# A change to a kernel

A Trainium2 kernel in raw Bass. Each change is traced through the code before it is run; then its result is given, and at the end why.

## The inputs

From the reference program:

~~~python
D_MODEL = 1024
BATCH = 1
SEQ = 256
DEPTH = 1
N_META = 16
BLOCK = 128
PAD_FRONT = BLOCK - N_META
N_HEADS = 8
QK_NOPE = 64
QK_ROPE = 32
V_DIM = 64
Q_LORA = 256
KV_LORA = 128
ROPE_THETA = 10000.0
ATTN_SCALE = (QK_NOPE + QK_ROPE) ** -0.5
ATTN_WIDTH = N_HEADS * V_DIM
CONV_DIM = 512
CONV_GROUPS = 8
CONV_W = 3
MIX_WIDTH = ATTN_WIDTH + CONV_DIM
IN_COLS = Q_LORA + KV_LORA + QK_ROPE + 3 * CONV_DIM
SPLITS = [Q_LORA, Q_LORA + KV_LORA, Q_LORA + KV_LORA + QK_ROPE,
          Q_LORA + KV_LORA + QK_ROPE + CONV_DIM, Q_LORA + KV_LORA + QK_ROPE + 2 * CONV_DIM]
N_GROUPS = 4
EXPERTS_PER_GROUP = 8
N_EXPERTS = N_GROUPS * EXPERTS_PER_GROUP
TOP_K = 2
D_FF = 256
EPS = 1e-6
NEG_INF = -1e30
POOL_WIDTH = 512
POOL_WINDOWS = (2, 4, 8, 16)
N_POOL_GROUPS = len(POOL_WINDOWS)
POOL_GROUP = POOL_WIDTH // N_POOL_GROUPS
N_Q_HEADS = 8
N_KV_HEADS = 2
HEAD_DIM = 64
Q_GROUP = N_Q_HEADS // N_KV_HEADS
Q_WIDTH = N_Q_HEADS * HEAD_DIM
KV_WIDTH = N_KV_HEADS * HEAD_DIM
def setup_inputs(seed=0):
    out = dict(first_inputs(seed))
    for name, value in second_inputs(seed + 1).items():
        if name != "x":
            out[name + "_2"] = value
    return out
def setup_inputs(seed=0):
    import zlib
    import numpy as np
    out = dict(_drawn_inputs(seed))
    spreads = {}
    factors = {'b_group_router': 4.423,
     'b_expert_router': 2.716,
     'norm_mix_2': 3.51,
     'pool_scale_2': 4.219,
     'sink_2': 64.0,
     'norm_ffn_2': 8.0}
    for name, (base, spread) in spreads.items():
        noise = np.random.default_rng([zlib.crc32(name.encode()), seed]).standard_normal(out[name].shape)
        drawn = base * np.exp(spread * noise) if base else spread * noise
        out[name] = __import__('jax').numpy.asarray(drawn.astype(out[name].dtype))
    for name, factor in factors.items():
        out[name] = (out[name] * factor).astype(out[name].dtype)
    return out
~~~

## The kernel

This version passes the check below. Parts that the changes do not touch are left out, as marked.

~~~python
from contextlib import ExitStack
import concourse.bass as bass
from concourse import mybir
F32 = mybir.dt.float32
F32R = mybir.dt.float32r
I32 = mybir.dt.int32
ALU = mybir.AluOpType
ACT = mybir.ActivationFunctionType
AX = mybir.AxisListType
P = 128
D = 1024
DT = D // P
TOK = 256
NT = TOK // P
META = 16
COLS = META + TOK
EPS = 1e-6
BIG = 1e30
HEADS = 8
NOPE, ROPE, VD = 64, 32, 64
QKD = NOPE + ROPE
QL, KVL = 256, 128
ZA = QL + KVL + ROPE
# ... lines 24 to 34 left out
PAD = 8
# ... lines 36 to 38 left out
SLOTS = 8
SLOT = 2048
# ... lines 41 to 48 left out
MOE_AT = B1 - 3
SHARED_GROUP = 2
SHARED_AT = MOE_AT + SHARED_GROUP * MOE_GROUP
ASIDE, ASIDE_WORK = 7, 5
# ... lines 53 to 55 left out
C_ID = 0
C_FREQ = C_ID + P
C_POS = C_FREQ + ROPE // 2
C_NHALF = C_POS + 1
C_FIRST = C_NHALF + 1
# ... lines 61 to 68 left out
CN = C_QS + CT
V_GMIX = 0
V_GQ = V_GMIX + DT
# ... lines 72 to 74 left out
V_GCONV = V_GATT + CT
V_GFFN = V_GCONV + CT
V_GMIX2 = V_GFFN + DT
V_GFFN2 = V_GMIX2 + DT
V_PSC = V_GFFN2 + DT
V_RB = V_PSC + 4
# ... lines 81 to 83 left out
VN = V_PG + 4 * P
# ... lines 85 to 90 left out
def two_blocks(nc, x, meta, consts, small, gains, positions, stream, out):
    ctx = ExitStack()
    with ctx:
# ... lines 94 to 97 left out
        ring = sb("ring", [P, SLOTS, SLOT])
        ring_r = nc.alloc_sbuf_tensor_at("ring_r", [P, SLOTS, SLOT], F32R, offset=nc.sbuf_base - 4 * SLOTS * SLOT)
        h = sb("h", [P, NT, D])
        cst = sb("cst", [P, CN])
        vec = sb("vec", [P, VN])
# ... lines 103 to 123 left out
        def cut(*shape, dt=F32):
            n = 1
            for s in shape:
                n *= s
            a = (work if dt is F32 else work_r)[:, top[0]:top[0] + n]
            top[0] += n
            assert top[0] <= WORK, top
            if len(shape) == 2:
                return a.rearrange("p (a b) -> p a b", b=shape[1])
            return a
        ps = ctx.enter_context(nc.psum_tensor("ps", [P, 8, 512], F32))
        ident = cst[:, C_ID:C_ID + P]
# ... lines 136 to 138 left out
        def scol(n):
            a = top_stat[0]
            top_stat[0] += n
            return stat[:, a:a + n]
        top_stat = [0]
        xn = cut(NT + 1, D)
        zt_at = top[0]
        zt = cut(NT + 1, ZA)
# ... lines 147 to 151 left out
        cmix = work[:, cmix_at:cmix_at + 2 * NT * 512].rearrange("p (a b) -> p a b", b=512)
        ckvT = cut(COLS)
        qT = cut(HEADS, TOK)
        kT = cut(HEADS, COLS)
        v1 = cut(NT + 1, 3 * VD * HEADS // 2)
        mrg = cut(CT, TOK)
        gct = cut(2, COLS)
        u_t = cut(COLS)
# ... lines 160 to 165 stand in the diff
        pm1 = work[:, zt_at:zt_at + 3 * 384].rearrange("p (a b) -> p a b", b=384)
        pt1 = work[:, zt_at + 3 * 384:zt_at + 5 * 384].rearrange("p (a b) -> p a b", b=384)
        gmix = work[:, cmix_at:cmix_at + NT * D].rearrange("p (a b) -> p a b", b=D)
        mix = work[:, cmix_at - NT * D:cmix_at].rearrange("p (a b) -> p a b", b=D)
# ... lines 170 to 172 left out
        mixb = xg.rearrange("p a b -> p (a b)").rearrange("p (a b) -> p a b", b=D)
# ... lines 174 to 212 left out
        ssx, msx, rsx = scol(3), scol(3), scol(3)
        ssz, msz, rsz = scol(5), scol(5), scol(5)
        nmx, psum_, rinv = scol(16), scol(16), scol(16)
        msm, rsm = scol(4), scol(4)
        ssa, msa, rsa = scol(2), scol(2), scol(2)
        ssb, msb, rsb = scol(2), scol(2), scol(2)
        ssc, msc, rsc = scol(2), scol(2), scol(2)
        ssd, msd, rsd = scol(2), scol(2), scol(2)
        ssc2, msc2, ssd2, msd2 = scol(2), scol(2), scol(2), scol(2)
        sse, mse, rse = scol(2), scol(2), scol(2)
        ssf, msf, rsf = scol(2), scol(2), scol(2)
# ... lines 224 to 229 stand in the diff
        full2 = [sem(f"slot2_full{i}") for i in range(SLOTS)]
        used, split_used = sem("slots_used"), sem("split_used")
        names = """init ss_done rs_done xn_done turn_ps turn_act turn_dve z_ps z_sb rz_done zn_done kr_done
            conv_ps gc_sb conv_done convg_done mrg_high t3_ps c_sb kr_sb q_ps q_sb kn_ps kn_sb v_ps v_sb qr_done
            qt_ps qt_act qt_dve s_ps pad_done cu_done nm_done e_done p_done pt_ps pt_sb o_ps sq_done ssm_ps msm_done
            rsm_done mix_ps mix_done h1_done xh_done xl_done hst_ps hst_sb lg_ps route_a route_b route_c route_d
            chosen_done rank_ps rounds_done sgu_ps ssg_done hs_done cms_done gmix_done gmoe_done dve_step pool_step sin_in tab_done
# ... lines 237 to 256 left out
        def slot_ready(eng, n):
            if is_aside(n):
                eng.wait_ge(full2[aside_number(n)], 16)
            else:
                eng.wait_ge(full[ring_number(n) % SLOTS], 16 * (ring_number(n) // SLOTS + 1))
        def count2(n):
            return 16 * (n // SLOTS + 1 + (1 if n % SLOTS < ASIDE else 0))
        def split_slot(k):
            if k < SPLIT1:
                n = k if k < Q_SLOT else k + 2
                return n % SLOTS, full[n % SLOTS], 16 * (n // SLOTS + 1)
            n = k - SPLIT1
            return place2(n), full2[n % SLOTS], count2(n)
        def split_high(act, k):
            for half in range(2):
                split_high_half(act, k, half)
        def split_high_half(act, k, half):
            place, came, count = split_slot(k)
            if half == 0:
                if k >= HIGHS:
                    act.wait_ge(split_used, k - HIGHS + 1)
                act.wait_ge(came, count)
            a = slice(half * D, (half + 1) * D)
            act.activation(w_hi[k % HIGHS][:, a], ring[:, place, a], ACT.Copy).then_inc(s["whi_done"], 1)
        def split_low_half(dve, k, half):
            dve.wait_ge(s["whi_done"], 2 * k + half + 1)
            a = slice(half * D, (half + 1) * D)
            place = split_slot(k)[0]
            dve.tensor_tensor(ring_r[:, place, a], ring[:, place, a], w_hi[k % HIGHS][:, a].bitcast(F32), ALU.subtract
                              ).then_inc(s["wlo_done"], 1)
        def split_pair(k):
            return w_hi[k % HIGHS], ring_r[:, split_slot(k)[0], :]
        def split_low(dve, k):
            for half in range(2):
                split_low_half(dve, k, half)
        def entry_at(n):
            if n < MOE_AT or n >= SHARED_AT + 3:
# ... lines 294 to 299 left out
        def conv_bank(m, kind):
            return ((3, 4, 5), (7, 7, 3), (5, 2, 5), (2, 5, 2))[m][kind]
# ... lines 302 to 309 left out
        def attention_out(act, hp):
            act.wait_ge(s["o_ps"], 4 * (hp + 1))
            act.activation(mrg_hi[:, hp, :], ps[:, 6 + hp % 2, 0:TOK], ACT.Copy, scale=vec[:, V_GATT + hp:V_GATT + hp + 1])
            act.activation(sq[:, hp, :], ps[:, 6 + hp % 2, 0:TOK], ACT.Square).then_inc(s["sq_done"], 1)
        def attention_low(dve, hp):
            dve.wait_ge(s["sq_done"], CT + hp + 1)
            dve.scalar_tensor_tensor(mrg_lo[:, hp, :], ps[:, 6 + hp % 2, 0:TOK], vec[:, V_GATT + hp:V_GATT + hp + 1],
                                     mrg_hi[:, hp, :].bitcast(F32), ALU.mult, ALU.subtract).then_inc(s["att_low"], 1)
        def attention2_out(act, hp):
            act.wait_ge(s["o2_ps"], 4 * (hp + 1))
            act.activation(at_hi[:, hp, :], ps[:, 6 + hp % 2, 0:TOK], ACT.Copy).then_inc(s["o2_sb"], 1)
# ... lines 321 to 324 left out
        def gate_out(act, m):
            act.wait_ge(s["g_ps"], m + 1)
            act.activation(gate[:, m, :], ps[:, m % 2, :], ACT.Copy).then_inc(s["g_sb"], 1)
# ... lines 328 to 330 left out
            return [n for n in range(at + 2, after + 2) if n < B2 + FFN_SLOTS]
        def ffn_slot(m):
            return B2 + m if m < 2 else B2 + 2 + 3 * ((m - 2) // 2) + m % 2
        TILES = [(0, META, 0), (1, P, META), (2, P, META + P)]
# ... lines 335 to 346 stand in the diff
                    if n == odd[0]:
                        sp.wait_ge(s["o_ps"], 2 * HEADS)
                        sp.wait_ge(s["convg_done"], CT)
                    if n == odd[ASIDE_WORK]:
                        sp.wait_ge(s["mix_ps"], 2 * NT)
                    sp.dma_start(home(n), stream[entry_at(n)]).then_inc(full2[aside_number(n)], 16)
                    continue
                gone = ring_entry(ring_number(n) - SLOTS)
                if 0 <= gone < Q_SLOT:
                    sp.wait_ge(split_used, gone + 1)
                elif Q_SLOT + 2 <= gone < SPLIT1 + 2:
                    sp.wait_ge(split_used, gone - 2 + 1)
                elif gone >= 0:
                    sp.wait_ge(used, gone + 1)
                sp.dma_start(home(n), stream[entry_at(n)]).then_inc(full[ring_number(n) % SLOTS], 16)
            sp.wait_ge(s["rounds_done"], 1)
            rounds = sp.value_load(rounds_i[0:1, 0:1], min_val=1, max_val=ROUNDS)
            with sp.Fori(LOOPED, rounds * GROUPS) as it:
                g = sp.snap(it % GROUPS)
                for k in range(MOE_GROUP):
                    n = B1 + MOE_GROUP + k
                    sp.wait_ge(used, it * MOE_GROUP + (B1 + k - SLOTS + 1))
                    sp.dma_start(home(n), stream[bass.ds(g * MOE_GROUP + B1 + k, 1)].rearrange("a p f -> p (a f)")
                                 ).then_inc(full[ring_number(n) % SLOTS], 16)
            for n in range(B2 + FFN_SLOTS):
                if n < SLOTS:
                    sp.wait_ge(used, rounds * (GROUPS * MOE_GROUP) + (B1 + n - SLOTS + 1))
                else:
                    sp.wait_ge(split_used, SPLIT1 + n - SLOTS + 1)
                sp.dma_start(ring[:, place2(n), :], stream[B1 + GROUPS * MOE_GROUP + n]
                             ).then_inc(full2[n % SLOTS], 16)
            for i in range(NT):
                for n in range(2):
                    sp.wait_ge(s["y_done"], 2 * i + n + 1)
                    sp.dma_start(out[i * P:(i + 1) * P, n * 512:(n + 1) * 512], xn2[:, i, n * 512:(n + 1) * 512]
                                 ).then_inc(out_st, 16)
            sp.wait_ge(out_st, 16 * 2 * NT)
        @block.scalar
# ... lines 385 to 422 stand in the diff
            split_high(act, 4)
            conv_gate(0)
            split_high(act, 5)
            act.wait_ge(s["t3_ps"], 1)
            for f in range(QL // P):
                act.activation(cqT[:, f, :], ps[:, 1, f * TOK:(f + 1) * TOK], ACT.Copy,
                               scale=vec[:, V_GQ + f:V_GQ + f + 1]).then_inc(s["c_sb"], 1)
            act.wait_ge(s["t3_ps"], 2)
            act.activation(ckvT, ps[:, 2, 0:COLS], ACT.Copy, scale=vec[:, V_GKV:V_GKV + 1]).then_inc(s["c_sb"], 1)
            act.wait_ge(s["t3_ps"], 3)
            act.activation(kT[NOPE:QKD, :, :], ps[NOPE:QKD, 0, 0:COLS].unsqueeze(1).to_broadcast([ROPE, HEADS, COLS]),
                           ACT.Copy).then_inc(s["kr_sb"], 1)
# ... lines 435 to 437 left out
            for i in range(NT):
                act.wait_ge(s["q_ps"], i + 1)
                act.activation(qtok[:, i, :], two_banks(4 + 2 * i)[:, 0:HEADS * QKD], ACT.Copy).then_inc(s["q_sb"], 1)
            act.wait_ge(s["pad_done"], 1)
# ... lines 442 to 446 left out
            for hp in range(0, HEADS // 2, 2):
                act.wait_ge(s["qt_ps"], hp + 1)
                act.activation(qT[0:QKD, 2 * hp:2 * hp + 2, :], ps[0:QKD, qt_bank(hp), :].rearrange("p (a b) -> p a b", b=TOK),
                               ACT.Copy).then_inc(s["qt_act"], 1)
            split_high(act, 7)
            def beside(u):
# ... lines 453 to 463 left out
                if u == 7:
                    act.wait_ge(s["conv_ps"], 3 * CT)
                    conv_square(3)
                    for m in range(CT):
                        act.activation(mrg_hi[:, CT + m, :], mrg[:, m, :], ACT.Copy,
                                       scale=vec[:, V_GCONV + m:V_GCONV + m + 1]).then_inc(s["mrg_high"], 1)
# ... lines 470 to 476 left out
            for u in range(2 * HEADS + 1):
                if u < 2 * HEADS:
                    nk = META + P if u % 2 == 0 else COLS
                    act.wait_ge(s["nm_done"], u + 1)
                    act.activation(pm1[:, u % 3, 0:nk], pm1[:, u % 3, 0:nk], ACT.Exp, bias=nmx[:, u:u + 1], scale=-1.0,
                                   accum_out=psum_[:, u:u + 1]).then_inc(s["e_done"], 1)
                if u:
                    w = u - 1
                    if w == 0:
                        act.wait_ge(s["pad_done"], 2)
# ... lines 487 to 489 left out
                    act.activation(pt1[0:META, w % 2, full_k:full_k + P], ps[0:META, 3 + w % 2, full_k:full_k + P],
                                   ACT.Copy).then_inc(s["pt_sb"], 1)
                    if FILL <= w < FILL + 4 * NT and (w - FILL) % 2:
                        j = (w - FILL) // 2
                        act.wait_ge(s["cm_ps"], j + 1)
                        act.activation(cmix[:, j, :], ps[:, share_bank(j), :], ACT.Copy).then_inc(s["cm_sb"], 1)
                beside(u)
            attention_out(act, CT - 1)
            for i in range(NT):
                act.wait_ge(s["mix_done"], 2 * i + 2)
                act.activation(two_banks(2 * i), mix[:, i, :], ACT.Square, accum_out=ssa[:, i:i + 1]).then_inc(s["ss_done"], 1)
            for i in range(NT):
                act.wait_ge(s["h1_done"], 2 * i + 2)
                act.activation(two_banks(2 * i), h[:, i, :], ACT.Square, accum_out=ssb[:, i:i + 1]).then_inc(s["ss_done"], 1)
                if i == 0:
                    act.wait_ge(s["turn_ps"], 8 + 2)
                    for t in range(DT // 2):
                        act.activation(tT[:, t, 0:P], ps[:, 4, t * P:(t + 1) * P], ACT.Copy,
                                       scale=vec[:, V_GFFN + t:V_GFFN + t + 1]).then_inc(s["turn_act"], 1)
            act.dma_start(gain[:], gains[:, 1, :]).then_inc(gain_in, 16)
            for i in range(NT):
                act.wait_ge(s["rs_done"], 3 + i + 1)
                act.activation(xh[:, i, :], h[:, i, :], ACT.Copy, scale=rsb[:, i:i + 1]).then_inc(s["xh_done"], 1)
# ... lines 513 to 521 left out
            def moe_group(it):
                for t in (0, 1, 4, 5):
                    act.wait_ge(s["xg_ps"], it * (DT // 2) + (t // 2 + 1))
                    act.activation(xg[:, t, :], ps[:, gather_bank(t), (t % 2) * TOK:(t % 2 + 1) * TOK], ACT.Copy,
                                   scale=vec[:, V_GFFN + t:V_GFFN + t + 1]).then_inc(s["xg_act"], 1)
                for p in range(PAIRS):
# ... lines 528 to 532 left out
                    for n in range(2):
                        act.wait_ge(s["y_ps"], it * (2 * PAIRS) + (2 * p + n + 1))
                        act.activation(yh[:, n * 512:(n + 1) * 512], ps[:, 6 + n, :], ACT.Copy,
                                       scale=wsl[:, p:p + 1]).then_inc(s["yh_done"], 1)
# ... lines 537 to 554 left out
            for i in range(NT):
                for n, sums in enumerate((ssd, ssd2)):
                    act.wait_ge(s["h2_done"], 2 * i + n + 1)
                    act.activation(xn2[:, i, column_half(n)], h[:, i, column_half(n)], ACT.Square, accum_out=sums[:, i:i + 1]
                                   ).then_inc(s["ss_done"], 1)
            split_high_half(act, SPLIT1, 1)
            act.dma_start(gain[:], gains[:, 2, :]).then_inc(gain_in, 16)
            for t in range(DT):
                act.wait_ge(s["turn_ps"], 16 + t + 1)
                act.activation(u_hi[:, t, :], ps[:, t, 0:TOK], ACT.Copy,
# ... lines 565 to 571 stand in the diff
                if c % 2:
                    split_high(act, SPLIT1 + 2 + c // 2)
            for c in range(CT):
                act.wait_ge(s["q2_ps"], c + 1)
                act.activation(q2T[:, c, :], ps[:, 4 + c, 0:TOK], ACT.Copy, scale=cst[:, C_QS + c:C_QS + c + 1]).then_inc(s["q2_sb"], 1)
                if c % 2:
                    split_high(act, SPLIT1 + 4 + c // 2)
# ... lines 579 to 592 left out
            for u in range(2 * HEADS + 1):
                if u < 2 * HEADS:
                    hd = u // 2
                    act.wait_ge(s["nm2_done"], u + 1)
                    act.activation(pm2[:, u % 3, :], pm2[:, u % 3, :], ACT.Exp, bias=nmx[:, u:u + 1], scale=-1.0,
                                   accum_out=psum_[:, u:u + 1])
                    act.activation(esink[:, u:u + 1], vec[:, V_SINK + hd:V_SINK + hd + 1], ACT.Exp,
                                   bias=nmx[:, u:u + 1]).then_inc(s["e2_done"], 1)
                if u:
                    w = u - 1
                    act.wait_ge(s["pt2_ps"], w + 1)
                    act.activation(pt2[:, w % 2, :], ps[:, 4 + w % 2, 0:TOK], ACT.Copy).then_inc(s["pt2_sb"], 1)
# ... lines 605 to 611 left out
            for m in range(4):
                act.wait_ge(s["yp_ps"], m + 1)
                act.activation(yp_hi[:, m, :], ps[:, (4, 5, 0, 1)[m], 0:TOK], ACT.Copy,
                               scale=vec[:, V_PSC + m:V_PSC + m + 1]).then_inc(s["yp_sb"], 1)
# ... lines 616 to 618 left out
            for m in range(DT):
# ... lines 620 to 622 left out
                act.activation(mg_hi[:, m, :], gate[:, m, 0:TOK], ACT.Copy).then_inc(s["mg_high"], 1)
            for n in range(20, B2 + 2):
                split_high(act, SPLIT1 + n)
            for i in range(NT):
                act.wait_ge(s["h3_done"], i + 1)
                act.activation(xn2[:, i, :], h[:, i, :], ACT.Square, accum_out=sse[:, i:i + 1]).then_inc(s["ss_done"], 1)
            for t in range(DT):
                act.wait_ge(s["turn_ps"], 24 + t + 1)
                act.activation(u_hi[:, t, :], ps[:, t, 0:TOK], ACT.Copy,
                               scale=vec[:, V_GFFN2 + t:V_GFFN2 + t + 1]).then_inc(s["turn_act"], 1)
            for m in range(F2T):
# ... lines 634 to 636 left out
                act.activation(fh_hi[:, m % 4, :], fh[:, m % 4, :], ACT.Copy).then_inc(s["fh_high"], 1)
                for n in ffn_splits(m):
                    split_high(act, SPLIT1 + n)
            for i in range(NT):
                act.wait_ge(s["h4_done"], i + 1)
                act.activation(xn2[:, i, :], h[:, i, :], ACT.Square, accum_out=ssf[:, i:i + 1]).then_inc(s["ss_done"], 1)
        @block.gpsimd
        def _(pool):
            steps = [0]
            def rstd(ss, ms, rs, n, done):
                pool.tensor_scalar(ms, ss, 1.0 / n, EPS, ALU.mult, ALU.add).then_inc(s["pool_step"], 1)
                steps[0] += 1
                pool.wait_ge(s["pool_step"], steps[0])
# ... lines 650 to 658 stand in the diff
            pool.wait_ge(s["z_sb"], 3)
            pool.tensor_scalar(msz[:, 0:3], ssz[:, 0:3], 1.0 / KVL, EPS, ALU.mult, ALU.add).then_inc(s["pool_step"], 1)
            pool.tensor_scalar(msz[:, 3:5], ssz[:, 3:5], 1.0 / QL, EPS, ALU.mult, ALU.add).then_inc(s["pool_step"], 1)
            steps[0] += 2
            pool.wait_ge(s["pool_step"], steps[0])
# ... lines 664 to 666 left out
            pool.memset(pm1[:, :, COLS:3 * P], 0.0).then_inc(s["pool_step"], 1)
            steps[0] += 1
            pool.wait_ge(s["pool_step"], steps[0])
            pool.memset(pt1[:, 0, P:2 * P], 0.0).then_inc(s["pool_step"], 1)
            steps[0] += 1
            pool.wait_ge(s["pool_step"], steps[0])
            pool.memset(pt1[:, 1, 2 * P:3 * P], 0.0).then_inc(s["pad_done"], 1)
# ... lines 674 to 685 left out
            pool.wait_ge(s["msm_done"], 1)
            power(msm, rsm).then_inc(s["rsm_done"], 1)
            for k, (ss, ms, rs) in enumerate(((ssa, msa, rsa), (ssb, msb, rsb))):
                for i in range(NT):
                    pool.wait_ge(s["ss_done"], 1 + NT * k + i + 1)
                    rstd(ss[:, i:i + 1], ms[:, i:i + 1], rs[:, i:i + 1], D, s["rs_done"])
# ... lines 692 to 698 stand in the diff
                steps[0] += 1
            def rstd_halves(count, ss, ms, ms2, rs):
                pool.wait_ge(s["ss_done"], count)
                pool.wait_ge(s["pool_step"], steps[0])
                pool.tensor_scalar(ms2, ss, 1.0 / D, ms, ALU.mult, ALU.add).then_inc(s["pool_step"], 1)
                steps[0] += 1
                pool.wait_ge(s["pool_step"], steps[0])
                power(ms2, rs).then_inc(s["rs_done"], 1)
# ... lines 707 to 714 left out
            for c, w in enumerate(POOL_WINDOWS):
                pool.wait_ge(s["z2_sb"], c + 1)
                src, half, k, wide = zp[:, c, :], 1, 0, TOK + 2 * PAD
                while half < w:
                    back, ahead = (1, 0) if half == 1 else (half // 2, half // 2)
                    lo, hi = half, wide - half + 1
                    pool.tensor_tensor(win[:, k % 2, lo:hi], src[:, lo - back:hi - back],
                                       src[:, lo + ahead:hi + ahead], ALU.add).then_inc(s["pool_step"], 1)
                    steps[0] += 1
                    pool.wait_ge(s["pool_step"], steps[0])
                    src, half, k = win[:, k % 2, :], 2 * half, k + 1
                pool.tensor_tensor(dp[:, c, :], src[:, PAD:PAD + TOK], cst[:, C_CNT + c * TOK:C_CNT + (c + 1) * TOK],
                                   ALU.mult).then_inc(s["pool_step"], 1)
                steps[0] += 1
                pool.wait_ge(s["pool_step"], steps[0])
                pool.tensor_tensor(dp[:, c, :], dp[:, c, :], zp[:, c, PAD:PAD + TOK], ALU.subtract).then_inc(s["dp_done"], 1)
# ... lines 731 to 735 left out
        def _(dve):
            steps = [0]
            def link(ins):
                ins.then_inc(s["dve_step"], 1)
                steps[0] += 1
                dve.wait_ge(s["dve_step"], steps[0])
            def halves(a, w):
                return a.rearrange("p (a b) -> p a b", b=w)
# ... lines 744 to 752 stand in the diff
            link(dve.tensor_scalar(posf[:, 1:3], posf[:, 1:3], float(META), None, ALU.add))
            NR = ROPE // 2
            ang, kk, red, co, ab = (tabs[:, j, :] for j in (2, 3, 4, 5, 6))
            link(dve.tensor_tensor(halves(ang, NR), cst[:, C_FREQ:C_FREQ + NR].unsqueeze(1).to_broadcast([P, 3, NR]),
                                   posf.unsqueeze(2).to_broadcast([P, 3, NR]), ALU.mult))
            link(dve.tensor_scalar(kk, ang, 1.0 / TWO_PI, ROUND_MAGIC, ALU.mult, ALU.add))
            link(dve.tensor_scalar(kk, kk, -ROUND_MAGIC, None, ALU.add))
            link(dve.scalar_tensor_tensor(red, kk, -PI_1, ang, ALU.mult, ALU.add))
            link(dve.scalar_tensor_tensor(red, kk, -PI_2, red, ALU.mult, ALU.add))
            link(dve.scalar_tensor_tensor(red, kk, -PI_3, red, ALU.mult, ALU.add))
# ... lines 763 to 780 stand in the diff
                dve.tensor_tensor(b, x2, sin, ALU.mult)
                dve.tensor_tensor(c, x2, cos, ALU.mult)
                link(dve.tensor_tensor(d, x1, sin, ALU.mult))
                dve.tensor_tensor(o1, a, b, ALU.subtract)
                return dve.tensor_tensor(o2, c, d, ALU.add)
            dve.wait_ge(s["z_sb"], 3)
            dve.wait_ge(s["tab_done"], 1)
            z0 = QL + KVL
            rope(zt[:, :, z0:z0 + NR], zt[:, :, z0 + NR:z0 + ROPE], halves(tabs[:, 0, :], NR), halves(tabs[:, 1, :], NR),
                 kr[:, :, NOPE:NOPE + NR], kr[:, :, NOPE + NR:QKD],
                 [halves(rt[:, j, 0:3 * NR], NR) for j in range(4)]).then_inc(s["kr_done"], 1)
            dve.wait_ge(s["rz_done"], 1)
            for i in range(NT + 1):
                last = dve.tensor_scalar(zt[:, i, QL:z0], zt[:, i, QL:z0], rsz[:, i:i + 1], None, ALU.mult)
                if i:
                    last = dve.tensor_scalar(zt[:, i, 0:QL], zt[:, i, 0:QL], rsz[:, 2 + i:3 + i], None, ALU.mult)
            last.then_inc(s["zn_done"], 1)
# ... lines 798 to 809 stand in the diff
                                  ).then_inc(s["conv_done"], 1)
            conv_taps(0)
            split_low(dve, 4)
            conv_gated(0)
            split_low(dve, 5)
# ... lines 815 to 837 left out
            def beside(u):
# ... lines 839 to 853 left out
                if u == 8:
                    for m in range(CT):
                        dve.wait_ge(s["mrg_high"], m + 1)
                        dve.scalar_tensor_tensor(mrg_lo[:, CT + m, :], mrg[:, m, :], vec[:, V_GCONV + m:V_GCONV + m + 1],
                                                 mrg_hi[:, CT + m, :].bitcast(F32), ALU.mult, ALU.subtract
                                                 ).then_inc(s["convg_done"], 1)
                if u in (9, 11, 15):
# ... lines 861 to 867 stand in the diff
                    dve.wait_ge(s["s_ps"], u + 1)
                    dve.tensor_tensor_reduce(pm1[:, u % 3, 0:nk], ps[:, u % 2, 0:nk], mask[:, COLS - nk:COLS], -ATTN_SCALE,
                                             BIG, ALU.add, ALU.min, nmx[:, u:u + 1]).then_inc(s["nm_done"], 1)
                if u:
                    w = u - 1
                    nk = META + P if w % 2 == 0 else COLS
                    dve.wait_ge(s["e_done"], w + 1)
                    link(dve.reciprocal(rinv[:, w:w + 1], psum_[:, w:w + 1]))
                    dve.tensor_scalar(pm1[:, w % 3, 0:nk], pm1[:, w % 3, 0:nk], rinv[:, w:w + 1], None, ALU.mult
                                      ).then_inc(s["p_done"], 1)
# ... lines 878 to 888 stand in the diff
                    dve.wait_ge(s["mix_ps"], j + 1)
                    dve.wait_ge(s["cms_done"], j + 1)
                    dve.scalar_tensor_tensor(mix[:, i, n * 512:(n + 1) * 512], ps[:, j, :], rsm[:, 2 * i:2 * i + 1],
                                             cmix[:, j, :], ALU.mult, ALU.add).then_inc(s["mix_done"], 1)
# ... lines 893 to 895 left out
            def added(i):
                dve.wait_ge(s["rs_done"], 1 + i + 1)
# ... lines 898 to 909 left out
            for k in range(1, 2 * NT):
                i, t = k // 2, DT // 2 * (k % 2)
                dve.wait_ge(s["turn_ps"], 8 + 2 * (k + 1))
                dve.tensor_tensor(tT[:, t:t + DT // 2, i * P:(i + 1) * P], halves(ps[:, 4 + k, :], P),
                                  vec[:, V_GFFN + t:V_GFFN + t + DT // 2].unsqueeze(2).to_broadcast([P, DT // 2, P]),
                                  ALU.mult).then_inc(s["turn_dve"], 1)
# ... lines 916 to 929 left out
            for i in range(NT):
                dve.wait_ge(s["lg_ps"], i + 1)
                dve.wait_ge(s["rs_done"], 3 + i + 1)
# ... lines 933 to 937 left out
            dve.tensor_tensor(rt_(1, GROUPS), gl, wide(gmax, GROUPS), ALU.subtract).then_inc(s["route_a"], 1)
# ... lines 939 to 946 left out
            dve.tensor_tensor(rt_(12, 1), m2, m1, ALU.subtract).then_inc(s["route_c"], 1)
            dve.tensor_tensor(chosen, h1, h2, ALU.add).then_inc(s["chosen_done"], 1)
            def low_rows(i):
                dve.wait_ge(s["xh_done"], i + 1)
                dve.scalar_tensor_tensor(xl[:, i, :], h[:, i, :], rsb[:, i:i + 1], xh[:, i, :].bitcast(F32),
                                         ALU.mult, ALU.subtract).then_inc(s["xl_done"], 1)
# ... lines 953 to 1041 left out
            for i in range(NT):
                dve.wait_ge(s["rs_done"], 5 + i + 1)
# ... lines 1044 to 1049 left out
            dve.wait_ge(s["rs_done"], 7 + 1)
            dve.tensor_scalar(xn2[:, 0, :], h[:, 0, :], rsd[:, 0:1], None, ALU.mult).then_inc(s["xn_done"], 1)
            dve.wait_ge(s["rs_done"], 7 + 2)
            for n in range(2):
                a = column_half(n)
                dve.tensor_scalar(xn2[:, 1, a], h[:, 1, a], rsd[:, 1:2], None, ALU.mult).then_inc(s["xn_done"], 1)
            for t in range(DT):
                dve.wait_ge(s["turn_act"], 12 + t + 1)
                dve.scalar_tensor_tensor(u_lo[:, t, :], ps[:, t, 0:TOK], vec[:, V_GMIX2 + t:V_GMIX2 + t + 1],
                                         u_hi[:, t, :].bitcast(F32), ALU.mult, ALU.subtract).then_inc(s["turn_dve"], 1)
# ... lines 1060 to 1082 left out
            for m in range(4):
                dve.wait_ge(s["yp_sb"], m + 1)
                dve.scalar_tensor_tensor(yp_lo[:, m, :], ps[:, (4, 5, 0, 1)[m], 0:TOK], vec[:, V_PSC + m:V_PSC + m + 1],
                                         yp_hi[:, m, :].bitcast(F32), ALU.mult, ALU.subtract).then_inc(s["yp_low"], 1)
# ... lines 1087 to 1103 left out
            for i in range(NT):
                dve.wait_ge(s["rs_done"], 9 + i + 1)
                dve.tensor_scalar(xn2[:, i, :], h[:, i, :], rse[:, i:i + 1], None, ALU.mult).then_inc(s["xn_done"], 1)
            for t in range(DT):
                dve.wait_ge(s["turn_act"], 20 + t + 1)
                dve.scalar_tensor_tensor(u_lo[:, t, :], ps[:, t, 0:TOK], vec[:, V_GFFN2 + t:V_GFFN2 + t + 1],
                                         u_hi[:, t, :].bitcast(F32), ALU.mult, ALU.subtract).then_inc(s["turn_dve"], 1)
# ... lines 1111 to 1123 left out
            for i in range(NT):
                dve.wait_ge(s["rs_done"], 11 + i + 1)
# ... lines 1126 to 1130 left out
        def _(pe):
            def mm(o, lhsT, rhs, start, stop, **kw):
                return pe.matmul(o, lhsT, rhs, start=start, stop=stop, **kw)
            def turn(o, a, rows=P):
                return pe.transpose(o, a, ident[0:rows, 0:rows])
            def split_ready(k, half):
                pe.wait_ge(s["wlo_done"], 2 * k + half + 1)
# ... lines 1138 to 1142 left out
            def chunk(o, k, half, acts, frees=0, turned_from=None, bank=0):
                split_ready(k, half)
                for t in range(DT):
                    if turned_from is not None:
                        pe.wait_ge(s["turn_dve"], turned_from + max(t, bank) + 1)
                    c = half * D + t * P
                    begin, last = triple(o, [w[:, c:c + P] for w in split_pair(k)], [a[:, t] for a in acts],
                                         t == 0, t == DT - 1)
                    if t == 0 and frees:
                        begin.then_inc(split_used, frees)
                return last
            def idle_products(o, lhsT, rhs, n):
# ... lines 1155 to 1168 stand in the diff
                for i, m, c in TILES:
                    q0 = 0 if i else QL
                    w = [a[:, (t % 4) * ZA + q0:(t % 4 + 1) * ZA] for a in split_pair(t // 4)]
                    begin, last = triple(ps[0:m, i, q0:ZA], [x[:, t, c:c + m] for x in (x_hi, x_lo)], w, t == 0, t == DT - 1)
                    if t == 4 and i == 0:
                        begin.then_inc(split_used, 1)
                    if t == DT - 1:
# ... lines 1176 to 1186 stand in the diff
                for i in range(NT):
                    last = turn(ps[:, 1, f * TOK + i * P:f * TOK + (i + 1) * P], zt[:, 1 + i, f * P:(f + 1) * P])
            last.then_inc(s["t3_ps"], 1)
            for i, m, c in TILES:
                last = turn(ps[:, 2, c:c + m], zt[0:m, i, QL:QL + KVL], m)
            last.then_inc(s["t3_ps"], 1)
            pe.wait_ge(s["kr_done"], 1)
            for i, m, c in TILES:
# ... lines 1195 to 1200 left out
            for hp in range(HEADS // 2):
                if hp == 2:
                    pe.wait_ge(s["kr_sb"], 1)
                if hp == 3:
                    pe.wait_ge(s["gc_sb"], 1)
                mm(ps[:, kn_bank(hp), 0:COLS], wkv[:, hp * P:(hp + 1) * P], ckvT, True, True).then_inc(s["kn_ps"], 1)
            slot_ready(pe, Q_SLOT)
            for i in range(NT):
                if i:
                    pe.wait_ge(s["gc_sb"], 2)
# ... lines 1211 to 1237 left out
            pe.wait_ge(s["pad_done"], 2)
# ... lines 1239 to 1280 left out
            for u in range(2 * HEADS):
# ... lines 1282 to 1284 left out
                if u < 6:
                    pe.wait_ge(*((s["v_sb"], 2), (s["qt_act"], 2), (s["gc_sb"], 3), (s["cu_done"], 3), (s["conv_done"], 3),
# ... lines 1287 to 1324 left out
            for i in range(NT):
                idle_products(ps[:, 7, :], w_hi[3][:, 0:P], w_hi[3][:, 0:512], 6 if i == 0 else 5)
                for t in range(DT):
# ... lines 1328 to 1332 left out
                    if t % 4 == 3:
                        last.then_inc(s["turn_ps"], 2)
            W, E = GROUPS + EXPERTS, EXPERTS
            for i in range(NT):
                for t in range(DT):
                    if i == t == 0:
                        pe.wait_ge(s["turn_act"], 8 + DT // 2)
                    elif t % 4 == 0:
                        pe.wait_ge(s["turn_dve"], 8 + 2 * i + t // 4)
# ... lines 1342 to 1352 left out
            mm(ps[:, 2, 2 * E:3 * E], ones, chosen[:, 1, :], False, True).then_inc(s["rank_ps"], 1)
# ... lines 1354 to 1481 left out
            def moe_slot(it):
                def ready(k):
                    n = B1 - ASIDE + k
                    pe.wait_ge(full[n % SLOTS], it * (16 * MOE_GROUP // SLOTS) + 16 * (n // SLOTS + 1))
# ... lines 1486 to 1621 left out
            def ffn_down(i2):
                n = B2 + 4 + 3 * i2 if i2 < F2T // 2 - 1 else B2 + FFN_SLOTS - 1
                pair = (2 * i2, 2 * i2 + 1)
                steps = [(m, q) for m in pair for q in range(2 * NT)]
                if i2 == F2T // 2 - 1:
                    steps = [(m, 2 * i + nn) for i in range(NT) for m in pair for nn in range(2)]
# ... lines 1628 to 1670 left out
def packed(inputs):
# ... lines 1672 to 1681 left out
    small = np.concatenate([
# ... lines 1683 to 1689 left out
def weight_stream(inputs):
# ... lines 1691 to 1703 left out
    def cols(a, lo, n=P):
# ... lines 1705 to 1728 left out
    q0, k0, v0, gp0, ga0 = 512, 1024, 1152, 1280, 2304
# ... lines 1730 to 1753 left out
def kernel(**inputs):
# ... lines 1755 to 1757 left out
    small, gains = packed(inputs)
# ... lines 1759 to 1774 left out
~~~

## The check

Each version is built for the chip and then run in the instruction-level simulator with its race detector on. The run must end, and the outputs must be finite and agree with the reference within bounds. A version can fail by a data race, a semaphore race, a deadlock, NaN or inf, wrong values, a read of memory that it has not written, or a refusal by the build. The simulator fills memory that was never written with NaN and refuses most reads of bytes that still belong to an earlier tile. The race detector takes semaphore waits and drains, with what follows from them, as order. Queue order serves between TensorE's matmuls and transposes, except in the row-tile case below; on another engine it does not order a compute instruction's write after an earlier compute instruction's read, whatever the distance. It also counts as data races, when nothing orders them, two engines on one PSUM bank and 32-partition quadrant, reads included; two matmuls from different row tiles of one tiling mode into one bank and quadrant; and two Pool instructions in which different Q7 cores both read or both write the same 16 partitions, the cores being counted from each operand's start partition. A wait on an engine's compute instruction covers its earlier compute instructions. Most reads of SBUF or PSUM bytes last written under another tensor's name are refused, padding included.

## Change 1, to the kernel above

~~~diff
--- before.py
+++ after.py
@@ -160,6 +160,7 @@
         cy = cut(TOK)
         sq = xn.rearrange("p a b -> p (a b)")[:, 0:2 * CT * TOK].rearrange("p (a b) -> p a b", b=TOK)
         rt = cut(4, HEADS * ROPE // 2)
+        ones_s, dg, rs_row = cut(P), cut(COLS), cut(COLS)
         meta_raw = mrg.rearrange("p a b -> p (a b)")[0:META, 0:D]
         x_hi, x_lo = (halved(turned[:, j, :], DT, COLS) for j in range(2))
         mrg_hi, mrg_lo = (halved(turned[:, j, :], DT, TOK) for j in range(2))
@@ -224,6 +225,7 @@
         nsink = scol(HEADS)
         esink = scol(16)
         posf = scol(3)
+        rs_sq, conv_scale = scol(3), scol(4)
         x_in, x1_in, out_st = sem("x_in"), sem("x1_in"), sem("out_st")
         const_in, const2_in, gain_in = sem("const_in"), sem("const2_in"), sem("gain_in")
         full = [sem(f"slot_full{i}") for i in range(SLOTS)]
@@ -335,12 +337,15 @@
         block = ctx.enter_context(nc.Block())
         @block.sync
         def _(sp):
+            sp.dma_start(cst[:, 0:C_FIRST], consts[:, 0:C_FIRST]).then_inc(const_in, 16)
             sp.dma_start(h[:, 0, :], x[0:P, :]).then_inc(x_in, 16)
             sp.dma_start(h[:, 1, :], x[P:TOK, :]).then_inc(x1_in, 16)
-            sp.dma_start(cst[:, 0:C_FIRST], consts[:, 0:C_FIRST]).then_inc(const_in, 16)
-            sp.dma_start(vec[:], small).then_inc(const_in, 16)
+            sp.dma_start(vec[:, 0:V_RB], small[:, 0:V_RB]).then_inc(const_in, 16)
+            for n in range(2):
+                sp.dma_start(ring[:, n, 0:4 * ZA], stream[n][:, 0:4 * ZA]).then_inc(full[n], 16)
+            sp.dma_start(vec[:, V_RB:], small[:, V_RB:]).then_inc(const2_in, 16)
             odd = range(MOE_AT + 1, ASIDE_END, 2)
-            order = list(range(MOE_AT)) + list(range(MOE_AT, MOE_AT + 2 * 6, 2)) + list(odd[:ASIDE_WORK])
+            order = list(range(2, MOE_AT)) + list(range(MOE_AT, MOE_AT + 2 * 6, 2)) + list(odd[:ASIDE_WORK])
             order += [MOE_AT + 12, MOE_AT + 14] + list(odd[ASIDE_WORK:]) + list(range(ASIDE_END, B1 + LOOPED * MOE_GROUP))
             for n in order:
                 if is_aside(n):
@@ -385,38 +390,44 @@
         def _(act):
             act.dma_start(meta_raw, meta).then_inc(x_in, 16)
             act.dma_start(pos_i[:], positions).then_inc(const_in, 16)
+            act.wait_ge(const_in, 48)
+            for t in range(DT):
+                act.wait_ge(s["turn_ps"], t + 1)
+                act.activation(x_hi[:, t, :], ps[:, t, 0:COLS], ACT.Copy,
+                               scale=vec[:, V_GMIX + t:V_GMIX + t + 1]).then_inc(s["turn_act"], 1)
+                if t % 4 == 3:
+                    split_high_half(act, 0, t // 4)
+            split_high(act, 1)
             act.wait_ge(x_in, 32)
             act.wait_ge(s["init"], 1)
             act.activation(xn[0:META, 0, :], meta_raw, ACT.Square, accum_out=ssx[0:META, 0:1])
             act.activation(xn[:, 1, :], h[:, 0, :], ACT.Square, accum_out=ssx[:, 1:2])
             act.wait_ge(x1_in, 16)
             act.activation(xn[:, 2, :], h[:, 1, :], ACT.Square, accum_out=ssx[:, 2:3]).then_inc(s["ss_done"], 1)
+            split_high(act, 2)
+            act.wait_ge(s["rs_done"], 1)
+            for i, m, _ in TILES:
+                act.wait_ge(s["z_ps"], i + 1)
+                rs = rsx[0:m, i:i + 1]
+                act.activation(xn[0:m, i, 0:KVL], ps[0:m, i, QL:QL + KVL], ACT.Square, scale=rs, accum_out=ssz[0:m, i:i + 1])
+                if i:
+                    act.activation(xn[0:m, i, KVL:KVL + QL], ps[0:m, i, 0:QL], ACT.Square, scale=rs,
+                                   accum_out=ssz[0:m, 2 + i:3 + i])
+                q0 = 0 if i else QL
+                act.activation(zt[0:m, i, q0:ZA], ps[0:m, i, q0:ZA], ACT.Copy, scale=rs).then_inc(s["z_sb"], 1)
             act.wait_ge(s["sin_in"], 1)
             act.activation(tabs[:, 1, :], tabs[:, 4, :], ACT.Sin)
             act.activation(tabs[:, 0, :], tabs[:, 5, :], ACT.Sin).then_inc(s["tab_done"], 1)
             act.dma_start(cst[:, C_FIRST:], consts[:, C_FIRST:]).then_inc(const2_in, 16)
             act.dma_start(gain[:], gains[:, 0, :]).then_inc(gain_in, 16)
-            split_high(act, 0)
-            for t in range(DT):
-                act.wait_ge(s["turn_ps"], t + 1)
-                act.activation(x_hi[:, t, :], ps[:, t, 0:COLS], ACT.Copy,
-                               scale=vec[:, V_GMIX + t:V_GMIX + t + 1]).then_inc(s["turn_act"], 1)
-            split_high(act, 1)
-            split_high(act, 2)
             split_high(act, 3)
-            for i, m, _ in TILES:
-                act.wait_ge(s["z_ps"], i + 1)
-                act.activation(xn[0:m, i, 0:KVL], ps[0:m, i, QL:QL + KVL], ACT.Square, accum_out=ssz[0:m, i:i + 1])
-                if i:
-                    act.activation(xn[0:m, i, KVL:KVL + QL], ps[0:m, i, 0:QL], ACT.Square,
-                                   accum_out=ssz[0:m, 2 + i:3 + i])
-                q0 = 0 if i else QL
-                act.activation(zt[0:m, i, q0:ZA], ps[0:m, i, q0:ZA], ACT.Copy).then_inc(s["z_sb"], 1)
+            act.wait_ge(s["z_ps"], 4)
+            act.activation(rs_row, ps[:, 6, 0:COLS], ACT.Copy).then_inc(s["z_sb"], 1)
             def conv_gate(m):
                 act.wait_ge(s["conv_ps"], 3 * m + 1)
                 if m >= 2:
                     act.wait_ge(s["cu_done"], m - 1)
-                act.activation(gct[:, m % 2, :], ps[:, conv_bank(m, 0), 0:COLS], ACT.Copy).then_inc(s["gc_sb"], 1)
+                act.activation(gct[:, m % 2, 0:TOK + 2], ps[:, conv_bank(m, 0), 0:TOK + 2], ACT.Copy).then_inc(s["gc_sb"], 1)
             def conv_square(m):
                 act.wait_ge(s["conv_done"], m + 1)
                 act.activation(sq[:, CT + m, :], mrg[:, m, :], ACT.Square).then_inc(s["sq_done"], 1)
@@ -565,7 +576,7 @@
                                scale=vec[:, V_GMIX2 + t:V_GMIX2 + t + 1]).then_inc(s["turn_act"], 1)
             split_high(act, SPLIT1 + 1)
             act.wait_ge(s["zpad_done"], 1)
-            act.wait_ge(const2_in, 16)
+            act.wait_ge(const2_in, 32)
             for c in range(4):
                 act.wait_ge(s["z2_ps"], c + 1)
                 act.activation(zp[:, c, PAD:PAD + TOK], ps[:, c, 0:TOK], ACT.Copy).then_inc(s["z2_sb"], 1)
@@ -650,9 +661,12 @@
                 power(ms, rs).then_inc(done, 1)
             def power(ms, rs):
                 return pool.tensor_tensor(rs, ms, cst[:, C_NHALF:C_NHALF + 1].to_broadcast([P, rs.shape[1]]), ALU.pow)
-            pool.memset(kT[QKD:P, :, :], 0.0).then_inc(s["pool_step"], 1)
-            steps[0] += 1
-            pool.wait_ge(s["pool_step"], steps[0])
+            for a, value in ((kT[QKD:P, :, :], 0.0), (ones_s, 1.0), (qT[QKD:P, :, :], 0.0)):
+                pool.memset(a, value).then_inc(s["pool_step"], 1)
+                steps[0] += 1
+                pool.wait_ge(s["pool_step"], steps[0])
+            pool.memset(v1, 0.0).then_inc(s["pad_done"], 1)
+            pool.wait_ge(s["pad_done"], 1)
             pool.wait_ge(const_in, 48)
             pool.wait_ge(s["ss_done"], 1)
             rstd(ssx, msx, rsx, D, s["rs_done"])
@@ -692,7 +706,7 @@
             pool.wait_ge(used, SHARED_AT)
             for a in (zp, win, k2T, v2):
                 pool.memset(a, 0.0).then_inc(s["zpad_done"], 1)
-            pool.wait_ge(const2_in, 16)
+            pool.wait_ge(const2_in, 32)
             def half_mean(count, ss, ms):
                 pool.wait_ge(s["ss_done"], count)
                 pool.tensor_scalar(ms, ss, 1.0 / D, EPS, ALU.mult, ALU.add).then_inc(s["pool_step"], 1)
@@ -744,9 +758,14 @@
             dve.memset(stat[:], 1.0)
             dve.memset(zt[:, 0, :], 0.0)
             dve.memset(kr, 0.0).then_inc(s["init"], 1)
-            dve.memset(qT[QKD:P, :, :], 0.0)
-            dve.memset(v1, 0.0).then_inc(s["pad_done"], 1)
             dve.wait_ge(const_in, 48)
+            for t in range(DT):
+                dve.wait_ge(s["turn_act"], t + 1)
+                dve.scalar_tensor_tensor(x_lo[:, t, :], ps[:, t, 0:COLS], vec[:, V_GMIX + t:V_GMIX + t + 1],
+                                         x_hi[:, t, :].bitcast(F32), ALU.mult, ALU.subtract).then_inc(s["turn_dve"], 1)
+                if t % 4 == 3:
+                    split_low_half(dve, 0, t // 4)
+            split_low(dve, 1)
             dve.wait_ge(s["init"], 1)
             dve.tensor_copy(posf[:, 0:1], cst[:, C_POS:C_POS + 1])
             link(dve.tensor_copy(posf[:, 1:3], pos_i[:]))
@@ -763,18 +782,16 @@
             link(dve.tensor_scalar(red, red, PI_F32, -PI_F32, ALU.min, ALU.max))
             link(dve.scalar_tensor_tensor(ab, red, -1.0, red, ALU.mult, ALU.min))
             dve.tensor_scalar(co, ab, TWO_PI / 4, None, ALU.add).then_inc(s["sin_in"], 1)
+            split_low(dve, 2)
             dve.wait_ge(s["rs_done"], 1)
-            dve.tensor_scalar(xn[0:META, 0, :], meta_raw, rsx[0:META, 0:1], None, ALU.mult)
-            for i in range(NT):
-                last = dve.tensor_scalar(xn[:, 1 + i, :], h[:, i, :], rsx[:, 1 + i:2 + i], None, ALU.mult)
+            link(dve.tensor_tensor(rs_sq, rsx, rsx, ALU.mult))
+            for i, m, c in TILES:
+                last = dve.tensor_scalar(dg[0:m, c:c + m], ident[0:m, 0:m], rs_sq[0:m, i:i + 1], None, ALU.mult)
             last.then_inc(s["xn_done"], 1)
-            split_low(dve, 0)
-            for t in range(DT):
-                dve.wait_ge(s["turn_act"], t + 1)
-                dve.scalar_tensor_tensor(x_lo[:, t, :], ps[:, t, 0:COLS], vec[:, V_GMIX + t:V_GMIX + t + 1],
-                                         x_hi[:, t, :].bitcast(F32), ALU.mult, ALU.subtract).then_inc(s["turn_dve"], 1)
-            for k in (1, 2, 3):
-                split_low(dve, k)
+            dve.memset(conv_scale, 1.0 / 512)
+            for i in range(NT):
+                dve.tensor_scalar(conv_scale[:, 2 * i + 1:2 * i + 2], rs_sq[:, 1 + i:2 + i], 1.0 / 512, None, ALU.mult)
+            split_low(dve, 3)
             def rope(x1, x2, cos, sin, o1, o2, temps):
                 a, b, c, d = temps
                 dve.tensor_tensor(a, x1, cos, ALU.mult)
@@ -798,12 +815,16 @@
             def conv_taps(m):
                 dve.wait_ge(s["gc_sb"], m + 1)
                 dve.wait_ge(s["conv_ps"], 3 * m + 2)
-                dve.tensor_tensor(u_t, gct[:, m % 2, :], ps[:, conv_bank(m, 1), 0:COLS], ALU.mult).then_inc(s["cu_done"], 1)
+                u = u_t[:, 0:TOK + 2]
+                dve.tensor_tensor(u, gct[:, m % 2, 0:TOK + 2], ps[:, conv_bank(m, 1), 0:TOK + 2], ALU.mult
+                                  ).then_inc(s["cu_done"], 1)
                 dve.wait_ge(s["cu_done"], m + 1)
+                dve.wait_ge(s["z_sb"], 4)
+                link(dve.tensor_tensor(u, u, rs_row[:, META - 2:COLS], ALU.mult))
                 w = [vec[:, V_CONV + k * CT + m:V_CONV + k * CT + m + 1] for k in range(3)]
-                link(dve.tensor_scalar(cy, u_t[:, META - 2:META - 2 + TOK], w[0], None, ALU.mult))
-                link(dve.scalar_tensor_tensor(cy, u_t[:, META - 1:META - 1 + TOK], w[1], cy, ALU.mult, ALU.add))
-                link(dve.scalar_tensor_tensor(cy, u_t[:, META:META + TOK], w[2], cy, ALU.mult, ALU.add))
+                link(dve.tensor_scalar(cy, u_t[:, 0:TOK], w[0], None, ALU.mult))
+                link(dve.scalar_tensor_tensor(cy, u_t[:, 1:1 + TOK], w[1], cy, ALU.mult, ALU.add))
+                link(dve.scalar_tensor_tensor(cy, u_t[:, 2:2 + TOK], w[2], cy, ALU.mult, ALU.add))
             def conv_gated(m):
                 dve.wait_ge(s["conv_ps"], 3 * m + 3)
                 dve.tensor_tensor(mrg[:, m, :], cy, ps[:, conv_bank(m, 2), 0:TOK], ALU.mult
@@ -861,7 +882,7 @@
                     attention_low(dve, (u - 7) // 4 if u < 15 else 2)
                 if 10 <= u < 14:
                     split_low_half(dve, 10 + (u - 10) // 2, u % 2)
-            dve.wait_ge(const2_in, 16)
+            dve.wait_ge(const2_in, 32)
             for u in range(2 * HEADS + 1):
                 if u < 2 * HEADS:
                     nk = META + P if u % 2 == 0 else COLS
@@ -878,11 +899,12 @@
                 beside(u)
             attention_low(dve, CT - 1)
             dve.wait_ge(s["ssm_ps"], 1)
-            dve.tensor_scalar(msm, ps[:, 5, 0:4], 1.0 / 512, EPS, ALU.mult, ALU.add).then_inc(s["msm_done"], 1)
+            link(dve.tensor_tensor(msm, ps[:, 5, 0:4], conv_scale, ALU.mult))
+            dve.tensor_scalar(msm, msm, EPS, None, ALU.add).then_inc(s["msm_done"], 1)
             dve.wait_ge(s["rsm_done"], 1)
             for j in range(2 * NT):
-                dve.tensor_scalar(cmix[:, j, :], cmix[:, j, :], rsm[:, 2 * (j // 2) + 1:2 * (j // 2) + 2], None, ALU.mult
-                                  ).then_inc(s["cms_done"], 1)
+                dve.tensor_scalar(cmix[:, j, :], cmix[:, j, :], rsm[:, 2 * (j // 2) + 1:2 * (j // 2) + 2],
+                                  rsx[:, 1 + j // 2:2 + j // 2], ALU.mult, ALU.mult).then_inc(s["cms_done"], 1)
             def mixed(i):
                 for n in range(2):
                     j = 2 * i + n
@@ -1155,14 +1177,16 @@
                 for _ in range(n):
                     mm(o, lhsT, rhs, True, True)
             pe.wait_ge(s["init"], 1)
-            idle_products(ps[:, 7, 0:ZA], zt[:, 0, 0:P], zt[:, 0, :], 12)
+            idle_products(ps[:, 7, 0:ZA], zt[:, 0, 0:P], zt[:, 0, :], 4)
             pe.wait_ge(const_in, 48)
-            pe.wait_ge(s["xn_done"], 1)
+            pe.wait_ge(x_in, 32)
             for t in range(DT):
-                turn(ps[:, t, 0:META], xn[0:META, 0, t * P:(t + 1) * P], META)
+                turn(ps[:, t, 0:META], meta_raw[:, t * P:(t + 1) * P], META)
             for t in range(DT):
-                turn(ps[:, t, META:META + P], xn[:, 1, t * P:(t + 1) * P])
-                turn(ps[:, t, META + P:COLS], xn[:, 2, t * P:(t + 1) * P]).then_inc(s["turn_ps"], 1)
+                turn(ps[:, t, META:META + P], h[:, 0, t * P:(t + 1) * P])
+            pe.wait_ge(x1_in, 16)
+            for t in range(DT):
+                turn(ps[:, t, META + P:COLS], h[:, 1, t * P:(t + 1) * P]).then_inc(s["turn_ps"], 1)
             for t in range(DT):
                 split_ready(t // 4, (t % 4) * ZA // D if t % 4 < 2 else 1)
                 pe.wait_ge(s["turn_dve"], max(t + 1, 3))
@@ -1176,11 +1200,17 @@
                         last.then_inc(s["z_ps"], 1)
             def conv_part(c):
                 m, kind = c // 3, c % 3
-                lo, w = (META, TOK) if kind == 2 else (0, COLS)
+                lo, w = (META, TOK) if kind == 2 else (META - 2, TOK + 2)
                 chunk(ps[:, conv_bank(m, kind), 0:w], 2 + c // 2, c % 2, [x[:, :, lo:lo + w] for x in (x_hi, x_lo)],
                       frees=1 - c % 2).then_inc(s["conv_ps"], 1)
-            for c in range(3):
-                conv_part(c)
+            conv_part(0)
+            pe.wait_ge(s["xn_done"], 1)
+            pe.wait_ge(s["pad_done"], 1)
+            for i, m, c in TILES:
+                last = mm(ps[:, 6, c:c + m], ones_s[0:m, :], dg[0:m, c:c + m], True, True)
+            last.then_inc(s["z_ps"], 1)
+            conv_part(1)
+            conv_part(2)
             pe.wait_ge(s["zn_done"], 1)
             pe.wait_ge(s["z_sb"], 3)
             for f in range(QL // P):
~~~

### Trace

1. Hunks in diff order.
 - `ones_s`, `dg`, `rs_row` are cut from `work`: 128 + 272 + 272 = 672 floats.
 - `rs_sq` and `conv_scale` take 7 columns of `stat`.
 - SP: the `cst` load goes first. `vec` is split at `V_RB`, with its tail on `const2_in`. Ring entries 0 and 1 load only `0:4 * ZA`, and `order` starts at 2.
 - ACT: `x_hi` and the splits of slots 0 and 1 come first, then the sums of squares, `z` scaled by `rs`, and `rs_row` from bank 6. `gct` narrows to 258 columns.
 - ACT, Pool and DVE waits on `const2_in` become 32.
 - Pool: memsets of `ones_s`, `qT` padding and `v1`, with `pad_done`.
 - DVE: `x_lo` first; `rs_sq`, `dg`, `conv_scale`; conv taps times `rs_row`; `msm` and `cmix` scaled.
 - PE: transposes of raw `meta_raw` and `h`, conv parts 258 wide, and three matmuls into bank 6.

2. Space: the cuts from `work` grow by 2688 bytes per partition and those from `stat` by 28. The total cannot be formed because `WORK` is left out. No finding.

3. `const_in`: `cst` 16, `vec[:, 0:V_RB]` 16 and positions 16 make 48, the value waited for. `C_ID`, `C_POS` and `C_NHALF` lie below `C_FIRST`. `V_GMIX` and the other gains up to `V_PSC` lie below `V_RB`. The exact place of `V_CONV` is on a left-out line. `const2_in` gets 16 from SP and 16 from ACT, and the printed waits ask for 32, so no partial count is trusted there.

4. Ring entries 0 and 1. The new load is `sp.dma_start(ring[:, n, 0:4 * ZA], stream[n][:, 0:4 * ZA])`. `ZA = QL + KVL + ROPE` = 256 + 128 + 32 = 416, so it writes columns 0 to 1663 of a 2048-column slot. Columns 1664 to 2047, 384 floats, are not written. `order` is now `range(2, MOE_AT)` at its head, so the loop does not load the remainder of entries 0 and 1. The semaphore count is right: `full[0]` and `full[1]` each reach 16, and the wait in `split_high_half` passes.

5. Question: does a reader touch columns 1664 to 2047 of slots 0 and 1? `split_slot(0)` gives `n = 0`, place 0, count 16. `split_high_half(act, 0, 0)` at t = 3 uses `a = slice(0, 1024)`, all written. At t = 7, `split_high_half(act, 0, 1)` uses `a = slice(1024, 2048)` and executes `act.activation(w_hi[k % HIGHS][:, a], ring[:, place, a], ACT.Copy)`. That reads 1024 columns, of which 1664 to 2047 were never loaded. `split_high(act, 1)` does the same on slot 1. The helper is not altered by the diff.

6. Could something else have written those bytes under the name `ring`? The first lines of DVE memset `stat`, `zt[:, 0, :]` and `kr`. Pool memsets `kT` padding, `ones_s`, `qT` padding and `v1`. Neither touches the ring. SP's later load into slot 0 of entry 8 waits for `split_used`, which PE raises only after the split of entry 0. ACT's own earlier instructions are two DMAs into `meta_raw` and `pos_i`. So the first read of ring columns 1664 to 2047 precedes any write on every schedule.

7. Does the garbage matter to the values? PE takes `(t % 4) * ZA + q0:(t % 4 + 1) * ZA`, at most column 1664, so no product uses the tail. `split_low_half` also reads the tail of `ring` and of `w_hi`, and stores the difference to `ring_r`. The NaN would stay out of the matmuls, but the check rejects most reads of memory that the version has not written, an ACT copy's among them. The value argument does not close it.

8. Ordering of the first phase. PE: `init`, `const_in` 48, `x_in` 32, eight meta and eight `h[:, 0]` transposes, `x1_in` 16, eight more with `turn_ps` 1 to 8. ACT raises `turn_act` 1 to 8 and DVE `turn_dve` 1 to 8. The t = 0 product into banks 0 to 2 waits for `max(1, 3)` = 3, so both readers of those banks have finished; t = 7 waits for 8, which frees bank 3 for `conv_part(0)` and bank 6 for the row product. No cycle appears: ACT's `ss_done` leads to Pool's `rs_done`, then DVE's `dg` and `xn_done`, then PE's fourth `z_ps`.

9. Bank 6 afterwards: ACT copies it to `rs_row` as `z_sb` 4, before `conv_gate(0)` raises `gc_sb` 1. The later q product into banks 6 and 7 sits behind `pe.wait_ge(s["gc_sb"], 2)`, which covers the copy. `conv_taps` waits for `z_sb` 4 before reading `rs_row`, whose 272 columns are all written; 14 to 271 is 258, matching `u`.

10. `dg` and `ones_s`: rows `0:m` of each column block are written and exactly those are read; `pad_done` 1 covers `ones_s` because Pool waits on each memset first. `meta_raw` aliases `mrg`, and DVE's first `mrg` write waits for `conv_ps` 3, later than PE's transposes, and it has already waited for `rs_done`, which follows ACT's reads.

11. Arithmetic: gate times value carries `rs` squared through `rs_row`. The missing third factor enters as `rs_sq / 512` in `conv_scale` columns 1 and 3 and as `rsx` in `cmix`. Columns 0 and 2 stay 1/512 for attention. This agrees algebraically.

12. `dve.memset(conv_scale, 1.0 / 512)` is followed by two DVE writes into columns 1 and 3 with no wait between. Does queue order serve for write after write? The Trainium skill's VectorE page describes a per-op drain but also says it does not make a same-engine read-after-write safe, so this remains a possible data race. It comes after `rs_done`.

13. Weighing. The read in step 5 is certain on every schedule and comes as ACT finishes the eighth transpose copy; the overlap in step 12 is only possible. Step 5 can surface as a refused read or as NaN on the way, and the nature of the fault is uninitialised ring columns. The forecast is a failure by a read of memory that was never written.

Verdict before the run: it reads memory that it has not written, or goes out of bounds (chance of passing: 5 in 100).

### Result

The version read memory that it had not written, or went out of bounds.

~~~text
RuntimeError: Attempt to read data for sbuf tensor ring (id: 6) accessed memory that's partially uninitialized
~~~

## Trying a fix

Step 5 found it: `ring` is partially uninitialized because only `0:4 * ZA`, 1664 columns, is loaded, while both split halves reach 2048. Entries 0 and 1 need splits ending at 1664, which keeps the short loads. Step 12's unwaited overlap in `conv_scale` also gets a `link`.

~~~diff
--- before.py
+++ after.py
@@ -270,4 +270,6 @@
             n = k - SPLIT1
             return place2(n), full2[n % SLOTS], count2(n)
+        def split_columns(k, half):
+            return slice(half * D, min((half + 1) * D, 4 * ZA if k < 2 else SLOT))
         def split_high(act, k):
             for half in range(2):
@@ -278,10 +280,10 @@
                 if k >= HIGHS:
                     act.wait_ge(split_used, k - HIGHS + 1)
-                act.wait_ge(came, count)
-            a = slice(half * D, (half + 1) * D)
+            act.wait_ge(came, count)
+            a = split_columns(k, half)
             act.activation(w_hi[k % HIGHS][:, a], ring[:, place, a], ACT.Copy).then_inc(s["whi_done"], 1)
         def split_low_half(dve, k, half):
             dve.wait_ge(s["whi_done"], 2 * k + half + 1)
-            a = slice(half * D, (half + 1) * D)
+            a = split_columns(k, half)
             place = split_slot(k)[0]
             dve.tensor_tensor(ring_r[:, place, a], ring[:, place, a], w_hi[k % HIGHS][:, a].bitcast(F32), ALU.subtract
@@ -789,5 +791,5 @@
                 last = dve.tensor_scalar(dg[0:m, c:c + m], ident[0:m, 0:m], rs_sq[0:m, i:i + 1], None, ALU.mult)
             last.then_inc(s["xn_done"], 1)
-            dve.memset(conv_scale, 1.0 / 512)
+            link(dve.memset(conv_scale, 1.0 / 512))
             for i in range(NT):
                 dve.tensor_scalar(conv_scale[:, 2 * i + 1:2 * i + 2], rs_sq[:, 1 + i:2 + i], 1.0 / 512, None, ALU.mult)
~~~

Both split helpers now stop at column 1664 for k 0 and 1, which is also the last column that the z products use; every semaphore count stays. The `link` orders the overlapping writes and adds one matched `dve_step`. The risk is a left-out reader of the tails of `w_hi[0]` or `w_hi[1]`, or a gain such as `V_CONV` lying past `V_RB`. Both seem unlikely, so a pass is expected. Chance of passing: 78 in 100.

The patched version passed the check.

The pass confirms that the bounded splits cure the refused read while the short loads stay; the patched version was not run on a chip. It does not show that step 12's overlap was a fault, so the `link` is unproven and may add more order than needed. The patch also moves `act.wait_ge(came, count)` out of `if half == 0:`, which the text before the run does not name; for entries 0 and 1 ACT has already passed that wait in the first half, so the move is no part of the cure. "both split halves reach 2048" is false: half 0 ends at 1024. "the last column" used is 1663; 1664 is the slice's end. The doubt about `V_CONV` rested on left-out lines.

## Why change 1 failed

The deciding rule is the check's: most reads of memory that the version has not written fail, as this ACT copy of `ring` does, whether or not a result depends on them. Before the change, entries 0 and 1 arrived by the SP loop as whole slots, which protected the same helpers.

On a chip (not run) only the checker objects: the split is elementwise, and PE's weight slices end at `(t % 4 + 1) * ZA`, at most 1664, so stale tail values reach no product.

The trace in hindsight. Steps 4 to 6 decided it. One false statement, in step 6: "ACT's own earlier instructions are two DMAs". By the read at t = 7, ACT has also issued eight `x_hi` copies and the first-half split of entry 0; none is shown writing `ring`, so the finding stands. Step 1's "conv parts 258 wide" is loose: it holds for two of the three kinds, while kind 2 stays at `TOK`, 256 columns; nothing rested on it.

Step 12's doubt, `memset(conv_scale, ...)` overlapped by later writes to columns 1 and 3, is not settled: the first run stopped with the refused read, and the patched version orders the two with a `link`, so no run shows the overlap tested alone. Steps 2, 3 and 9 rested partly on left-out lines: `WORK`, `V_CONV` and the q product.

To carry over. When a load is narrowed to the columns that the matmuls use, check every other reader of the buffer, such as a high/low split between load and matmul, for columns that nothing has written before the read.
